# A change to a kernel

A Trainium2 kernel in Tile. Each change is traced through the code before it is run; then its result is given, and at the end why.

## The inputs

From the reference program:

~~~python
D_MODEL = 1024
BATCH = 1
SEQ = 1024
DEPTH = 2
N_EVEN = (DEPTH + 1) // 2
N_ODD = DEPTH // 2
ALPHA = (2.0 * DEPTH) ** 0.25
BETA = (8.0 * DEPTH) ** -0.25
LN_EPS = 1e-5
CONV_DIM = D_MODEL // 2
CONV_WIDTH = 31
SGU_DIM = D_MODEL // 2
SGU_GROUPS = 4
SGU_GROUP_DIM = SGU_DIM // SGU_GROUPS
CHUNK = 128
AB_IN = 2 * CONV_DIM + 2 * SGU_DIM
AB_MIX = CONV_DIM + SGU_DIM
RWKV_HEAD = 64
RWKV_HEADS = D_MODEL // RWKV_HEAD
DECAY_LORA = 64
AAA_LORA = 64
GATE_LORA = 128
GN_EPS = 64e-5
FFN_HIDDEN = -(-8 * D_MODEL // (3 * 256)) * 256
kernel_name = 'hybrid_conv_sgu_rwkv7_deepnorm'
~~~

The reference program's inputs, by name, type and shape:

~~~text
x: float32 [1, 1024, 1024]
ab_w_in: float32 [1, 1024, 2048]
ab_b_in: float32 [1, 2048]
conv_w: float32 [1, 31, 1, 512]
conv_b: float32 [1, 512]
conv_norm_g: float32 [1, 512]
conv_norm_b: float32 [1, 512]
sgu_norm_g: float32 [1, 512]
sgu_norm_b: float32 [1, 512]
sgu_w: float32 [1, 4, 128, 128]
sgu_b: float32 [1, 4, 128]
ab_w_out: float32 [1, 1024, 1024]
ab_b_out: float32 [1, 1024]
rwkv_mu: float32 [1, 6, 1024]
rwkv_w_rkv: float32 [1, 3, 1024, 1024]
rwkv_w0: float32 [1, 1024]
rwkv_w_w1: float32 [1, 1024, 64]
rwkv_w_w2: float32 [1, 64, 1024]
rwkv_a0: float32 [1, 1024]
rwkv_a_w1: float32 [1, 1024, 64]
rwkv_a_w2: float32 [1, 64, 1024]
rwkv_g_w1: float32 [1, 1024, 128]
rwkv_g_w2: float32 [1, 128, 1024]
rwkv_k_k: float32 [1, 1024]
rwkv_k_a: float32 [1, 1024]
rwkv_r_k: float32 [1, 16, 64]
rwkv_ln_g: float32 [1, 1024]
rwkv_ln_b: float32 [1, 1024]
rwkv_w_out: float32 [1, 1024, 1024]
ffn_w_in: float32 [2, 1024, 5632]
ffn_w_out: float32 [2, 2816, 1024]
ln_mix_g: float32 [2, 1024]
ln_mix_b: float32 [2, 1024]
ln_ffn_g: float32 [2, 1024]
ln_ffn_b: float32 [2, 1024]
~~~

## The kernel

This version passes the check below. Parts that the changes do not touch are left out, as marked.

~~~python
from contextlib import ExitStack
import itertools
import math
import concourse.bass as bass
import concourse.tile as tile
from concourse import mybir
from concourse.masks import make_identity
F32 = mybir.dt.float32
F32R = mybir.dt.float32r
F16 = mybir.dt.float16
U8 = mybir.dt.uint8
U32 = mybir.dt.uint32
AF = mybir.ActivationFunctionType
ALU = mybir.AluOpType
PSUM = bass.MemoryType.PSUM
DRAM = bass.MemoryType.DRAM
P = 128
D = 1024
T = 1024
KT = 8
TH = 512
HID = 2816
NHT = HID // P
TAPS = 31
ALPHA = 4.0 ** 0.25
LN_EPS = 1e-5
GN_EPS = 64e-5
CDEC = math.exp(-0.5)
NH = 16
COLS = [("b_in", 12), ("conv_w", TAPS), ("conv_wp", 4 * 32), ("conv_b", 4), ("cn_g", 4), ("cn_b", 4),
        ("mu", 48), ("w0", 8), ("a0", 8), ("k_k", 8), ("k_a", 8), ("r_k", 8),
        ("mix0_g", 8), ("mix0_b", 8), ("ffn0_g", 8), ("ffn0_b", 8), ("mix1_g", 8), ("mix1_b", 8)]
COFF = {}
_o = 0
for _n, _c in COLS:
    COFF[_n] = _o
    _o += _c
NCOLS = _o
ROWS = ["ab_b_out", "mix0_g", "mix0_b", "ffn0_g", "ffn0_b", "mix1_g", "mix1_b", "ffn1_g", "ffn1_b",
        "rln_g", "rln_b"]
HROWS = ["b_v", "sn_g", "sn_b", "sgu_b"]
class Ctx:
    pass
def f(ap):
    return ap.bitcast(F32)
SLOT = 1056
N_ARENA, N_W, N_RAW, N_T = 33, 9, 4, 8
NB_A, NB_B, NB_C = 3, 3, 2
FIRST = 7
LN_A = {3: (0,), 4: (1,), 5: (2,), 6: (3,)}
JP = 4
KEEP = 6
BANKS = "bbbaaacc"
HG = 4
INV = 1
YLATE = 0
ORDER = "CIPCDIPICICCEIPDIEDPPICIPICICIPCI"
SCAN_EARLY = 32
E_EARLY, E_LOAD, E_TURN, E_PER, E_LN = 2, (175, 153, 140, 29), 33, 1, 1
CONV_DVE = (0,)
CONV_PE = (1, 2, 3)
CONV_B = 1
PUMP = dict(dve=5)
TB = 8
def build(tc, xT, xtok, w_ab, w_abv, w_abo, cols, rows, hrows, sguw, f_in, f_out, w_r, w_k, w_v, w_o,
          l_w1, l_a1, l_g1, l_w2, l_a2, l_g2, out, dbg=None):
    nc = tc.nc
    c = Ctx()
    c.tc, c.nc = tc, nc
    c.first_loads = None
    with ExitStack() as es:
        setup(c, es, rows, hrows)
        dram = es.enter_context(tc.tile_pool(name="dram", bufs=1, space=DRAM))
        xres = dram.tile([T, D], F32, name="xres")
        scr = {n: dram.tile([8, P, 8, P], F32, name=f"scr_{n}") for n in ("R", "K", "KN", "KA", "SW")}
        scrv = dram.tile([T, D], F32, name="scr_v")
        scry = dram.tile([T, D], F32, name="scr_y")
        def show(n, tiles):
            if dbg is not None and n in dbg:
                for i, a in enumerate(tiles):
                    nc.sync.dma_start(dbg[n][i * P:(i + 1) * P, :], a)
        res = [dram.tile([T, D], F32, name=f"res{i}") for i in range(2)]
        hscr = dram.tile([NHT, P, T], F32, name="scr_h")
        xc = phase_a(c, xT, xtok, w_ab, w_abv, w_abo, sguw, cols, res[0])
        def masks():
            c.scan = scan_const(c)
        x1 = ffn(c, 0, xc, f_in, f_out, "mix0", "ffn0", res[0], hscr, fp32_out=True, spill=xres, aside=masks)
        if dbg is not None and "b" in dbg:
            nc.sync.dma_start(dbg["b"], xres)
        scan = phase_d(c, scr, scrv, scry, l_g2)
        phase_c(c, x1, scr, scrv, w_r, w_k, w_v, l_w1, l_a1, l_g1, l_w2, l_a2, scan)
        if dbg is not None and "R" in dbg:
            for n in scr:
                nc.sync.dma_start(dbg[n], scr[n])
            nc.sync.dma_start(dbg["V"], scrv)
        xc = phase_e(c, scry, xres, w_o, scan, res[1])
        if dbg is not None and "Y" in dbg:
            nc.sync.dma_start(dbg["Y"], scry)
        ffn(c, 1, xc, f_in, f_out, "mix1", "ffn1", res[1], hscr, final=out)
def setup(c, es, rows, hrows):
    nc, tc = c.nc, c.tc
    const = es.enter_context(tc.tile_pool(name="const", bufs=1))
    c.pool = es.enter_context(tc.tile_pool(name="arena", bufs=1))
    c.psum = es.enter_context(tc.tile_pool(name="psum", bufs=1, space=PSUM))
    c.const = const
    colt = const.tile([P, NCOLS], F32, name="colt")
    c.colt = colt
    c.col = lambda n, i=0: colt[:, COFF[n] + i:COFF[n] + i + 1]
    c.colr = lambda n, i, k: colt[:, COFF[n] + i:COFF[n] + i + k]
    c.row = lambda n: rows[ROWS.index(n):ROWS.index(n) + 1, :]
    c.hrow = lambda n: hrows[HROWS.index(n):HROWS.index(n) + 1, :]
    c.ident = const.tile([P, P], F32, name="ident")
    make_identity(nc, c.ident)
    c.mhalf = const.tile([P, 64], F32, name="mhalf")
    nc.vector.memset(c.mhalf, -0.5)
def big(c, name, dtype=F32, cols=1024):
    t = c.pool.tile([P, SLOT * 4 // mybir.dt.size(dtype)], dtype, name=name, tag="big", bufs=N_ARENA)
    return t[:, 0:cols]
def tmp(c, name, dtype=F32):
    return c.pool.tile([P, 512], dtype, name=name, tag="t", bufs=N_T)
def small(c, shape, name, tag, bufs=4):
    return c.pool.tile(shape, F32, name=name, tag=tag, bufs=bufs)
def bank(c, which, name, shape=None, dtype=F32):
    return c.psum.tile(shape or [P, 512], dtype, name=name, tag="ps" + which,
                       bufs=dict(a=NB_A, b=NB_B, c=NB_C)[which])
def bcast_row(c, row_ap, n, name):
    t = c.pool.tile([P, 1024], F32, name=name, tag="row", bufs=2)
    c.nc.sync.dma_start(t[:, 0:n], row_ap[:, 0:n].to_broadcast([P, n]))
    return t
def raw_load(c, src, n=1024):
    raw = c.pool.tile([P, 1024], F32, name="wraw", tag="wraw", bufs=N_RAW)
    d = c.nc.sync.dma_start(raw[:, 0:n], src)
    if c.first_loads:
        after(c, d, c.first_loads)
    return raw
def load_unit(c, src, arena=False, lo_eng=None):
    nc = c.nc
    raw = raw_load(c, src)
    if arena:
        hi, lo = big(c, "whi", F32R), big(c, "wlo", F32R)
    else:
        hi = c.pool.tile([P, 1024], F32R, name="whi", tag="w", bufs=N_W)
        lo = c.pool.tile([P, 1024], F32R, name="wlo", tag="w", bufs=N_W)
    nc.scalar.copy(hi, raw)
    (lo_eng or nc.vector).tensor_tensor(lo, raw, f(hi), op=ALU.subtract)
    return hi, lo
def split(c, hi, lo, src, on_act=True, eng=None):
    nc = c.nc
    if on_act:
        nc.scalar.copy(hi, src)
    else:
        nc.vector.tensor_copy(hi, src)
    return (eng or nc.vector).tensor_tensor(lo, src, f(hi), op=ALU.subtract)
def pace(c, ins):
    return after(c, ins, c.last_mm)
def after(c, ins, dep):
    c.tc.add_manual_dep(ins.ins, dep.ins.name, mybir.DependencyInfo(
        mybir.DependencyClass.NoSync, mybir.DependencyReason.SCHED_ONLY), reason="pace")
    return ins
def act_half(c, name):
    r = []
    for q in range(4):
        hi = big(c, f"{name}h", F32R).rearrange("p (k t) -> p k t", k=2)
        lo = big(c, f"{name}l", F32R).rearrange("p (k t) -> p k t", k=2)
        r.append((hi, lo))
    return r
def mm3(c, ps, lhs, rhs, start, stop, ls, rs):
    nc = c.nc
    (ah, al), (bh, bl) = lhs, rhs
    nc.tensor.matmul(ps, ls(ah), rs(bh), start=start, stop=False)
    nc.tensor.matmul(ps, ls(ah), rs(bl), start=False, stop=False)
    c.last_mm = nc.tensor.matmul(ps, ls(al), rs(bh), start=False, stop=stop)
def proj_T(c, ps, unit, xs, m=P):
    for k in range(KT):
        mm3(c, ps, unit, xs[k // 2], k == 0, k == KT - 1, lambda w: w[:, k * m:(k + 1) * m],
            lambda a: a[:, k % 2, 0:TH])
def proj_tok(c, ps, units, xs, t, turn=None):
    for k in range(KT):
        mm3(c, ps, xs[k // 2], units[k // 2], k == 0, k == KT - 1, lambda a: a[:, k % 2, t * P:(t + 1) * P],
            lambda w: w[:, (k % 2) * 512:(k % 2) * 512 + 512])
        if turn:
            turn(k)
def norm_stats(c, n):
    return small(c, [P, n // 512, 6], "bst", f"bst{n // 512}")
def norm(c, dst, src, n, st=None, shift=False):
    nc = c.nc
    if st is None:
        st = norm_stats(c, n)
        for i in range(n // 512):
            nc.vector.bn_stats(st[:, i, :], src[:, i * 512:(i + 1) * 512])
    mv = small(c, [P, 2], "bmv", "bmv")
    nc.vector.bn_aggr(mv, st)
# ... lines 193 to 195 left out
    c.last_pow = nc.gpsimd.tensor_tensor(r, ve, c.mhalf[:, 0:1], op=ALU.pow)
    if dst is None and not shift:
        return mv[:, 0:1], r
    nb = small(c, [P, 1], "nb", "nb")
    nc.vector.scalar_tensor_tensor(nb, mv[:, 0:1], -1.0, r, op0=ALU.mult, op1=ALU.mult)
    if dst is None:
        return nb, r
    nc.scalar.activation(dst, src, AF.Identity, bias=nb, scale=r)
def ln_to_T(c, acc, tt, gname, dest, norms, fp32_out=False, st=None):
    nc = c.nc
    norm(c, acc, acc, D, st)
    nc.sync.dma_start(norms[tt * P:(tt + 1) * P, :], acc)
    h, col = tt // 4, (tt % 4) * P
    if not fp32_out:
        xt = dest.x[tt] = big(c, "xt").rearrange("p (k t) -> p k t", k=KT)
    for q in range(2):
        pt = bank(c, "b", "pt", [P, 4, P])
        for j in range(4):
            nc.tensor.transpose(pt[:, j, :], acc[:, (q * 4 + j) * P:(q * 4 + j + 1) * P], c.ident)
        for j in range(4):
            k = q * 4 + j
            d = dest[h][k // 2][:, k % 2, 1 + col:1 + col + P] if fp32_out else xt[:, k, :]
            if j % 2 == 0:
                nc.vector.tensor_scalar(d, pt[:, j, :], c.col(gname + "_g", k), c.col(gname + "_b", k),
                                        op0=ALU.mult, op1=ALU.add)
            else:
                nc.scalar.activation(d, pt[:, j, :], AF.Identity, bias=c.col(gname + "_b", k),
                                     scale=c.col(gname + "_g", k))
        if not fp32_out and h == 0:
            dest.put(c, ("11", "21")[q], tt, xt[:, q * 4:q * 4 + 4, :])
class Seven:
    def __init__(self):
        self.x, self.B = [None] * 8, {}
    def put(self, c, name, t, src):
        if name not in self.B:
            self.B[name] = [tuple(big(c, "xc" + e, F32R).rearrange("p (k t) -> p k t", k=2) for e in "hl")
                            for _ in range(2)]
        s = slice(t % 4 * P, t % 4 * P + P)
        for e, (hi, lo) in enumerate(self.B[name]):
            split(c, hi[:, :, s], lo[:, :, s], src[:, 2 * e:2 * e + 2, :])
    def combine(self, c):
        sub = lambda d, a, b: c.nc.vector.tensor_tensor(d, a, b, op=ALU.subtract)
        x11, x21 = [x[:, 0:4, :] for x in self.x[0:4]], [x[:, 4:8, :] for x in self.x[0:4]]
        x12, x22 = [x[:, 0:4, :] for x in self.x[4:8]], [x[:, 4:8, :] for x in self.x[4:8]]
        for t in range(4):
            t2 = tmp(c, "t2").rearrange("p (k t) -> p k t", k=4)
            sub(x11[t], x12[t], x11[t])
            sub(t2, x22[t], x11[t])
            self.put(c, "t2", t, t2)
            sub(x21[t], x21[t], t2)
        for t in range(4):
            self.put(c, "t1", t, x11[t])
        for t in range(4):
            sub(x12[t], x22[t], x12[t])
            self.put(c, "t3", t, x12[t])
        for name, x in (("t4", x21), ("22", x22)):
            for t in range(4):
                self.put(c, name, t, x[t])
def ln_gain(c, x, rows):
    c.nc.gpsimd.tensor_tensor(x, x, rows[0], op=ALU.mult)
    c.nc.gpsimd.tensor_tensor(x, x, rows[1], op=ALU.add)
def ln_rows(c, name):
    return bcast_row(c, c.row(name + "_g"), D, "g_row"), bcast_row(c, c.row(name + "_b"), D, "b_row")
def phase_a(c, xT, xtok, w_ab, w_abv, w_abo, sguw, cols, res):
    nc = c.nc
    xs, loads = [], []
    def load_x(h, qs=range(4)):
        if len(xs) <= h:
            xs.append(act_half(c, "x"))
        for q in qs:
            raw = big(c, "xraw")
            loads.append(nc.sync.dma_start(raw, xT[h, :, q * 1024:(q + 1) * 1024]))
            if len(loads) > 1:
                after(c, loads[-1], loads[-2])
            split(c, xs[h][q][0], xs[h][q][1], raw.rearrange("p (k t) -> p k t", k=2))
    yin = [None] * 4
    consts = {}
    def load_consts():
        ca, cb, cc = big(c, "ca"), big(c, "cb"), big(c, "cc")
        for d, n in ((ca[:, 0:512], "b_v"), (ca[:, 512:], "sn_g"), (cb[:, 0:512], "sn_b"), (cb[:, 512:], "sgu_b")):
            nc.sync.dma_start(d, c.hrow(n).to_broadcast([P, 512]))
            consts[n] = d
        wsT = cc[:, 0:512].rearrange("p (g t) -> p g t", g=4)
        nc.sync.dma_start(wsT, sguw)
        nc.gpsimd.affine_select(wsT, wsT, pattern=[[0, 4], [1, P]], compare_op=ALU.is_ge, fill=0.0, base=0,
                                channel_multiplier=-1)
        consts["wsT"] = wsT
    acc = [None] * 8
    queue, co = {}, []
    def pump(n=None):
        for k, g in list(queue.items()):
            for _ in range(n or PUMP[k]):
                if next(g, "end") == "end":
                    del queue[k]
                    break
    ready = set()
    done = {(j, h): False for j in range(4) for h in range(2)}
    def drain(h):
        while not all(done[j, h] for j in range(4)):
            pump(1)
    def in_proj():
        for j in range(4):
            if j == 0:
# ... lines 299 to 304 left out
                c.first_loads = loads[FIRST]
            else:
                wv, wg = load_unit(c, w_ab[j]), load_unit(c, w_ab[4 + j])
            for h in range(2):
# ... lines 309 to 312 left out
                proj_T(c, pg, wg, xs[h])
                sg = tmp(c, "sg")
                nc.scalar.activation(sg, pg, AF.Sigmoid, bias=c.col("b_in", 4 + j))
                if j == h == 0:
                    co.extend([[big(c, "co").rearrange("p (k t) -> p k t", k=2) for _ in range(2)] for _ in range(2)])
                    queue.update(dve=conv_dve())
                    nc.vector.tensor_tensor(same, c.ident[:, 0:32], c.ident[:, 32:64], op=ALU.add)
                    nc.vector.tensor_tensor(same, same, c.ident[:, 64:96], op=ALU.add)
                    nc.vector.tensor_tensor(same, same, c.ident[:, 96:128], op=ALU.add)
                if h == 0:
                    yin[j] = big(c, "yin", cols=30 + T + 2)
                    nc.vector.memset(yin[j][:, 0:30], 0.0)
                    nc.vector.memset(yin[j][:, 30 + T:], 0.0)
                nc.vector.scalar_tensor_tensor(yin[j][:, 30 + h * TH:30 + (h + 1) * TH], pv, c.col("b_in", j), sg,
                                               op0=ALU.add, op1=ALU.mult)
                ready.add((j, h))
                pump()
            if j in CONV_PE:
                shifted(j)
            if j - 1 in CONV_PE:
                conv_pe(j - 1)
    same = c.const.tile([P, 32], F32, name="same")
    Y, Wd = {}, {}
    def shifted(j):
        Y[j] = [big(c, "ysh", cols=1052) for _ in range(4)]
        for g in range(4):
            for s_ in range(4):
                nc.sync.dma_start(Y[j][g][32 * s_:32 * s_ + 32, :], yin[j][32 * g:32 * g + 32, s_:s_ + 1052])
        w = small(c, [P, 32], "wtap", "wtap", 2)
        nc.vector.tensor_copy(w, c.colr("conv_wp", j * 32, 32))
        nc.vector.memset(w[96:128, 28:32], 0.0)
        Wd[j] = c.pool.tile([P, 1024], F32, name="wdiag", tag="row", bufs=2)
        nc.vector.tensor_tensor(Wd[j].rearrange("p (b c) -> p b c", c=32), w.unsqueeze(2).to_broadcast([P, 32, 32]),
                                same.unsqueeze(1).to_broadcast([P, 32, 32]), op=ALU.mult)
    def conv_pe(j):
        for h in range(2):
            p = bank(c, "c", "pcv")
            for b in range(TB):
                for g in range(4):
                    c.last_mm = nc.tensor.matmul(
                        p[32 * g:32 * g + 32, :], Wd[j][:, b * P + 32 * g:b * P + 32 * g + 32],
                        Y[j][g][:, h * TH + 4 * b:h * TH + 4 * b + TH], start=b == 0, stop=b == TB - 1,
                        skip_group_check=True)
            nc.scalar.activation(co[h][j // 2][:, j % 2, :], p, AF.Identity, bias=c.col("conv_b", j))
            done[j, h] = True
    def u_proj(j):
        wu = first_u if j == 0 else load_unit(c, w_ab[8 + j])
        for h in range(2):
            pu = bank(c, "a", "pu")
            proj_T(c, pu, wu, xs[h])
            if j == h == 0:
                v_mix(7, v)
            g = tmp(c, "ug")
            nc.scalar.activation(g, pu, AF.Gelu_apprx_tanh, bias=c.col("b_in", 8 + j))
            z = u[h][j // 2][:, j % 2, :]
            nc.vector.tensor_tensor(z, z, g, op=ALU.mult)
            pump()
        if j % 2 == 1:
            for h in range(2):
                split(c, yz[h][2 + j // 2][0], yz[h][2 + j // 2][1], u[h][j // 2])
    def v_proj(tt, units, v):
        p = bank(c, "a", "pvv")
        proj_tok(c, p, units, xs[tt // 4], tt % 4)
        v[tt] = tmp(c, "v")
        nc.vector.tensor_tensor(v[tt], p, consts["b_v"], op=ALU.add)
        nc.scalar.activation(v[tt], v[tt], AF.Gelu_apprx_tanh)
        mean, r = norm(c, None, v[tt], 512)
        nc.vector.scalar_tensor_tensor(v[tt], v[tt], mean, consts["sn_g"], op0=ALU.subtract, op1=ALU.mult)
        nc.vector.scalar_tensor_tensor(v[tt], v[tt], r, consts["sn_b"], op0=ALU.mult, op1=ALU.add)
    def v_mix(tt, v):
        h, t = tt // 4, tt % 4
        p = bank(c, "c", "psv", [P, 4, P])
        for g in range(4):
            nc.tensor.matmul(p[:, g, :], v[tt][:, g * P:(g + 1) * P], consts["wsT"][:, g, :], start=True, stop=True)
        for e in range(2):
            nc.vector.tensor_tensor(u[h][e][:, :, t * P:(t + 1) * P], p[:, 2 * e:2 * e + 2, :],
                                    consts["sgu_b"].rearrange("p (g t) -> p g t", g=4)[:, 2 * e:2 * e + 2, :],
                                    op=ALU.add)
    def taps(j, h):
        return (co[h][j // 2][:, j % 2, :], lambda i: yin[j][:, h * TH + i:h * TH + i + TH],
                lambda i: c.col("conv_w", j * TAPS + i), c.col("conv_b", j))
    def conv_dve():
        for j, h in itertools.product(CONV_DVE, range(2)):
            while (j, h) not in ready:
                yield
            o, src, w, b = taps(j, h)
            pace(c, nc.vector.tensor_scalar(o, src(0), w(0), b, op0=ALU.mult, op1=ALU.add))
            for i in range(1, TAPS):
                yield
                pace(c, nc.vector.scalar_tensor_tensor(o, src(i), w(i), o, op0=ALU.mult, op1=ALU.add))
            done[j, h] = True
            yield
    def conv_norm(tt):
        h, t = tt // 4, tt % 4
        pt = bank(c, "b", "ct", [P, 4, P])
        for j in range(4):
            nc.tensor.transpose(pt[:, j, :], co[h][j // 2][:, j % 2, t * P:(t + 1) * P], c.ident)
        nb, r = norm(c, None, pt.rearrange("p j t -> p (j t)"), 512, shift=True)
        for e in range(2):
            nc.scalar.activation(co[h][e][:, :, t * P:(t + 1) * P], pt[:, 2 * e:2 * e + 2, :], AF.Identity, bias=nb,
                                 scale=r)
    def conv_act(tt):
        h, t = tt // 4, tt % 4
        p2 = bank(c, "b", "ct2", [P, 4, P])
        for j in range(4):
            nc.tensor.transpose(p2[:, j, :], co[h][j // 2][:, j % 2, t * P:(t + 1) * P], c.ident)
        ys = tmp(c, "ys").rearrange("p (j t) -> p j t", j=4)
        for j in range(4):
            nc.scalar.activation(ys[:, j, :], p2[:, j, :], AF.Silu, bias=c.col("cn_b", j), scale=c.col("cn_g", j))
        for e in range(2):
            hi, lo = yz[h][e]
            split(c, hi[:, :, t * P:(t + 1) * P], lo[:, :, t * P:(t + 1) * P], ys[:, 2 * e:2 * e + 2, :])
    xc = Seven()
    def ln(tt):
        ln_to_T(c, acc[tt], tt, "mix0", xc, res)
# ... lines 428 to 432 left out
    for tt in range(8):
# ... lines 434 to 470 left out
    for tt in range(8):
# ... lines 472 to 482 left out
    for tt in range(4, 8):
        ln(tt)
    return xc
def ffn(c, layer, xc, f_in, f_out, before, lnname, res, hscr, fp32_out=False, final=None, spill=None, aside=None):
    nc = c.nc
    def block(src):
        t_ = c.pool.tile([P, 1024], F32R, name="wb", tag="w", bufs=N_W)
        hi, lo = t_[:, 0:512], t_[:, 512:1024]
        split(c, hi, lo, src)
        return hi, lo
    def prod(ps, w, name, start=False):
        for k in range(4):
            (ah, al), (bh, bl) = w, xc.B[name][k // 2]
            for i, (a_, b_) in enumerate(((ah, bh), (ah, bl), (al, bh))):
                c.last_mm = nc.tensor.matmul(ps, a_[:, k * P:(k + 1) * P], b_[:, k % 2, :],
                                             start=start and k == i == 0, stop=False, skip_group_check=True)
    done = {}
    def first(j, raw):
        keep_ = big(c, "p1")
        p1, sg = keep_[:, 0:512], keep_[:, 512:1024]
        px = bank(c, "a", "px")
        prod(px, block(raw[:, 0:512]), "11", True)
        nc.scalar.copy(p1, px)
        yield
        prod(px, block(raw[:, 512:1024]), "21")
        nc.scalar.activation(sg, px, AF.Silu)
        done[j] = p1, sg
        yield
    def hidden(j):
        raw, rup = raw_load(c, f_in[layer, 2 * j]), raw_load(c, f_in[layer, 2 * j + 1])
        half = None
        if j not in done:
            half = first(j, raw)
            next(half)
        a11, a12, a21, a22 = raw[:, 0:512], raw[:, 512:1024], rup[:, 0:512], rup[:, 512:1024]
        sums = [c.pool.tile([P, 1024], F32, name="sums", tag="row", bufs=2) for _ in range(2)]
        s1, s3, s2, s4 = [t_[:, e * 512:(e + 1) * 512] for t_ in sums for e in range(2)]
        nc.vector.tensor_tensor(s1, a21, a22, op=ALU.add)
        nc.vector.tensor_tensor(s2, s1, a11, op=ALU.subtract)
        nc.vector.tensor_tensor(s3, a11, a21, op=ALU.subtract)
        nc.vector.tensor_tensor(s4, a12, s2, op=ALU.subtract)
        py, pz = bank(c, "b", "py"), bank(c, "c", "pz")
        prod(py, block(s2), "t2", True)
        if half is None:
            p1 = done[j][0]
            u2 = tmp(c, "u2")
            nc.vector.tensor_tensor(u2, py, p1, op=ALU.add)
            prod(pz, block(s1), "t1", True)
            prod(py, block(s3), "t3")
        u3 = tmp(c, "u3")
        if half is not None:
            prod(pz, block(s1), "t1", True)
            next(half)
            p1 = done[j][0]
            u2 = tmp(c, "u2")
            nc.vector.tensor_tensor(u2, py, p1, op=ALU.add)
            prod(py, block(s3), "t3")
        p1, sg = done.pop(j)
        hf = big(c, "hf")
        nc.vector.tensor_tensor(u3, py, p1, op=ALU.add)
        nc.vector.tensor_tensor(u3, pz, u3, op=ALU.add)
        prod(py, block(a22), "t4")
        up = tmp(c, "up")
        nc.vector.tensor_tensor(up, py, p1, op=ALU.add)
        nc.vector.tensor_tensor(hf[:, 0:512], up, sg, op=ALU.mult)
        prod(pz, block(s4), "22")
        nc.vector.tensor_tensor(u2, pz, u2, op=ALU.add)
        nc.scalar.activation(u2, u2, AF.Silu)
        nc.vector.tensor_tensor(hf[:, 512:1024], u3, u2, op=ALU.mult)
        nc.sync.dma_start(hscr[j], hf)
    acc, dest, kept = [None] * 8, [], {}
    def load_hidden(i):
        raw = raw_load(c, hscr[i])
        hi, lo = big(c, "hh", F32R), big(c, "hl", F32R)
        split(c, hi, lo, raw)
        return hi, lo
    def down(n):
# ... lines 560 to 562 left out
        def mm(tt, i, hs, w):
            if i == 0:
                ps[tt] = bank(c, BANKS[tt], "pd")
            mm3(c, ps[tt], hs, w, i == 0, i == NHT - 1, lambda y: y[:, tt * P:(tt + 1) * P], lambda w_: w_)
            if i == NHT - 1:
                if n == 0:
                    st[tt] = norm_stats(c, D)
                nc.vector.scalar_tensor_tensor(acc[tt][:, s], acc[tt][:, s], ALPHA, ps[tt], op0=ALU.mult, op1=ALU.add)
                nc.vector.bn_stats(st[tt][:, n, :], acc[tt][:, s])
        def load(i):
            hs = kept[i] if i in kept else load_hidden(i)
            if n == 0 and i in tail:
                kept[i] = hs
            return hs, block(raw_load(c, f_out[layer, i][:, s], 512)[:, 0:512])
# ... lines 577 to 585 left out
        if n:
            ops = [load(i) for i in tail]
            for tt in range(8):
                for i, (hs, w) in zip(tail, ops):
                    mm(tt, i, hs, w)
                if final is not None:
                    ln_out(tt)
                elif tt > 1:
# ... lines 594 to 598 left out
    def ln_out(tt):
        a, rows_ = acc[tt], slice(tt * P, (tt + 1) * P)
        mean, r = norm(c, None, a, D, st[tt])
        if tt < 7:
            nb = small(c, [P, 1], "nb", "nb")
            nc.vector.scalar_tensor_tensor(nb, mean, -1.0, r, op0=ALU.mult, op1=ALU.mult)
        for n in range(2):
            s = slice(n * 512, (n + 1) * 512)
            if n == 0 and tt < 7:
                nc.scalar.activation(a[:, s], a[:, s], AF.Identity, bias=nb, scale=r)
                nc.gpsimd.tensor_tensor(a[:, s], a[:, s], g_row[:, s], op=ALU.mult)
                nc.gpsimd.tensor_tensor(a[:, s], a[:, s], b_row[:, s], op=ALU.add)
            else:
                nc.vector.scalar_tensor_tensor(a[:, s], a[:, s], mean, g_row[:, s], op0=ALU.subtract, op1=ALU.mult)
                nc.vector.scalar_tensor_tensor(a[:, s], a[:, s], r, b_row[:, s], op0=ALU.mult, op1=ALU.add)
            (nc.sync if n else nc.scalar).dma_start(final[rows_, s], a[:, s])
    def ln(tt):
        a = acc[tt]
        if tt % 4 == 0:
            if fp32_out:
                dest.append([big(c, "x1", cols=1056).rearrange("p (k t) -> p k t", k=2) for _ in range(4)])
                for q in range(4):
                    first = dest[-1][q][:, :, 0:1]
                    if tt == 0:
                        nc.vector.memset(first, 0.0)
                    else:
                        nc.vector.tensor_copy(first, dest[0][q][:, :, TH:TH + 1])
            else:
                dest.append(act_half(c, "xf"))
        ln_to_T(c, a, tt, lnname, dest, spill, fp32_out=fp32_out, st=st[tt])
    for j in range(JP):
        for _ in first(j, raw_load(c, f_in[layer, 2 * j])):
            pass
        if j == 0:
            xc.combine(c)
    for j in range(NHT):
        hidden(j)
        if j == 1 and aside:
            aside()
    rows_ = ln_rows(c, before)
    down(0)
    if final is not None:
        g_row, b_row = ln_rows(c, lnname)
    down(1)
    return dest
def phase_c(c, x1, scr, scrv, w_r, w_k, w_v, l_w1, l_a1, l_g1, l_w2, l_a2, scan):
    nc = c.nc
    sel2 = c.scan.sel2
    ghid = c.ghid = [big(c, f"ghid{i}", F32R) for i in range(2)]
    def spill(n, k, h, src):
        dst = scr[n][4 * h:4 * h + 4, :, k, :].rearrange("c p t -> p c t")
        nc.sync.dma_start(dst, src.rearrange("p (c t) -> p c t", c=4))
    c.omu = c.const.tile([P, 48], F32, name="omu")
    nc.vector.tensor_scalar(c.omu, c.colr("mu", 0, 48), -1.0, 1.0, op0=ALU.mult, op1=ALU.add)
    jobs = []
    def add(gen, steps):
        jobs.append([gen, steps])
    def step(left=1):
        n = -(-sum(j[1] for j in jobs) // (left + 1))
        for _ in range(n):
            if next(jobs[0][0], "end") == "end":
                assert jobs[0][1] == 1
            jobs[0][1] -= 1
            if not jobs[0][1]:
                jobs.pop(0)
    def flush():
        while jobs:
            step(0)
    def mix(h, i, r):
        for k in range(KT):
            if k % 2 == 0:
                r.append((big(c, "xih", F32R).rearrange("p (k t) -> p k t", k=2),
                          big(c, "xil", F32R).rearrange("p (k t) -> p k t", k=2)))
            x = x1[h][k // 2][:, k % 2, :]
            t_ = tmp(c, "xit")
            nc.scalar.activation(t_, x[:, 0:TH], AF.Copy, scale=c.col("mu", i * 8 + k))
            hi, lo = r[k // 2]
            nc.vector.scalar_tensor_tensor(t_, x[:, 1:1 + TH], c.omu[:, i * 8 + k:i * 8 + k + 1], t_, op0=ALU.mult,
# ... lines 677 to 680 left out
    def heavy(h, i):
        r = []
        add(mix(h, i, r), KT)
        return r
    def light(h, i, src, m, func, out):
        pair = m == 64
        def steps():
            r = []
            if pair:
                u = c.pool.tile([P, 1024], F32R, name="whl", tag="w", bufs=N_W).rearrange("p (k e m) -> p k e m", k=KT, e=2)
# ... lines 691 to 695 left out
            def mm(k):
                if pair:
                    nc.tensor.matmul(p, u[:, k].rearrange("p e m -> p (e m)"), r[k // 2][0][:, k % 2, 0:TH],
                                     start=k == 0, stop=k == KT - 1, skip_group_check=True)
                    nc.tensor.matmul(p[0:m, :], u[:, k, 0, :], r[k // 2][1][:, k % 2, 0:TH],
                                     start=False, stop=k == KT - 1, skip_group_check=True)
                else:
                    mm3(c, p[0:m, :], u, r[k // 2], k == 0, k == KT - 1, lambda w: w[:, k * m:(k + 1) * m],
                        lambda a: a[:, k % 2, 0:TH])
# ... lines 705 to 723 left out
    def unit2(src):
        raw = raw_load(c, src)
        u = c.pool.tile([P, 1024], F32R, name="whl", tag="w", bufs=N_W)
        nc.scalar.copy(u, raw)
        nc.vector.tensor_tensor(u[64:], raw[64:], f(u[64:]), op=ALU.subtract)
        return u
    def lora2(u, hid, k):
        p = bank(c, "c", "pl")
        s = slice(k * P, (k + 1) * P)
        nc.tensor.matmul(p, u[:, s], hid[0], start=True, stop=False)
        c.last_mm = nc.tensor.matmul(p, u[0:64, s], hid[1], start=False, stop=True)
        return p
    def low_rank(h):
        hid = []
        for n in range(2):
            t_ = c.pool.tile([P, 1024], F32R, name="hid", tag="row", bufs=2)
            hid.append((t_[:, 0:512], t_[0:64, 512:1024]))
        light(h, 1, l_w1, 64, AF.Tanh, hid[0])
        add(w_steps(h, hid[0]), KT)
        light(h, 4, l_a1, 64, None, hid[1])
        return hid[1]
    def w_steps(h, hw):
        uw = unit2(l_w2)
        for k in range(KT):
            p = lora2(uw, hw, k)
            sw = sp()
            nc.scalar.activation(sw, p, AF.Sigmoid, bias=c.col("w0", k))
            spill("SW", k, h, sw)
            if k < KT - 1:
                yield
    def gate(h):
        light(h, 5, l_g1, P, AF.Sigmoid, [g[:, h * TH:(h + 1) * TH] for g in ghid])
# ... lines 756 to 805 left out
    def do_r(h, xi, rest=None):
        for k in range(KT):
            p = bank(c, "a", "pr")
            proj_T(c, p, load_unit(c, w_r[k]), xi)
            r = sp()
            nc.scalar.copy(r, p)
            spill("R", k, h, r)
            if rest and k == 0:
                rest()
            step(KT - 1 - k)
    def do_v(h, xi, rest=None, turn=None):
        for n in range(2):
            units = [load_unit(c, w_v[n, q]) for q in range(4)]
            for t in range(4):
# ... lines 820 to 824 left out
                nc.sync.dma_start(scrv[tt * P:(tt + 1) * P, n * 512:(n + 1) * 512], v)
                if rest and n == t == 0:
                    rest()
                step(7 - n * 4 - t)
# ... lines 829 to 845 left out
    turns = itertools.islice(scan, SCAN_EARLY)
    do_v(1, xv, turn=lambda k: k % 2 and next(turns, None))
def level_view(ap, m, second):
    v = ap.rearrange("p h (b e m) -> p h b e m", e=2, m=m)
    return v[:, :, :, 1 if second else 0, :]
def scan_const(c):
    nc, const = c.nc, c.const
    s = Ctx()
    PR = HG // 2
    s.sel2 = const.tile([P, 2], F32, name="sel2")
    nc.gpsimd.memset(s.sel2, 1.0)
    nc.gpsimd.affine_select(s.sel2, s.sel2, pattern=[[-64, 2]], compare_op=ALU.is_ge, fill=0.0, base=0,
                            channel_multiplier=1)
    nc.gpsimd.affine_select(s.sel2, s.sel2, pattern=[[64, 2]], compare_op=ALU.is_ge, fill=0.0, base=63,
                            channel_multiplier=-1)
    s.ident16 = const.tile([P, P], F16, name="ident16")
    nc.vector.tensor_copy(s.ident16, c.ident)
    s.rst = const.tile([P, PR, P], F32, name="rst")
    nc.vector.memset(s.rst, 1.0)
    nc.vector.memset(s.rst[:, :, 0:1], 0.0)
    s.mA = const.tile([P, 4, P], U8, name="mA")
    mtmp = lambda n: c.pool.tile([P, 1024], F32, name="mtmp", tag="row", bufs=2)[:, 0:n]
    ta = mtmp(512).rearrange("p (a t) -> p a t", a=4)
    nc.gpsimd.memset(ta, 1.0)
    for i in range(4):
        nc.gpsimd.affine_select(ta[:, i, :], ta[:, i, :], pattern=[[1, P]], compare_op=ALU.is_ge, fill=0.0,
                                base=-(i % 2), channel_multiplier=-1)
    nc.gpsimd.tensor_copy(s.mA, ta)
    s.mT, s.mTT = {}, {}
    m = 1
    while m < P:
        nb = P // (2 * m)
        for which in (0, 1):
            t_ = mtmp(P)
            nc.gpsimd.memset(t_, 1.0)
            v = t_.rearrange("p (b e m) -> p b e m", e=2, m=m)
            lo_, hi_ = (-m, 2 * m - 1) if which == 0 else (0, m - 1)
            nc.gpsimd.affine_select(v, v, pattern=[[-2 * m, nb], [0, 2], [0, m]], compare_op=ALU.is_ge,
                                    fill=0.0, base=lo_, channel_multiplier=1)
            nc.gpsimd.affine_select(v, v, pattern=[[2 * m, nb], [0, 2], [0, m]], compare_op=ALU.is_ge,
                                    fill=0.0, base=hi_, channel_multiplier=-1)
            nc.gpsimd.memset(v[:, :, 1 - which, :], 0.0)
            d = const.tile([P, HG, 64], U8, name=f"mk{m}_{which}")
            nc.gpsimd.tensor_copy(d.rearrange("p h (b m) -> p h b m", m=m),
                                  v[:, :, which, :].unsqueeze(1).to_broadcast([P, HG, nb, m]))
            (s.mTT if which else s.mT)[m] = d
        m *= 2
    s.rkb = const.tile([P, 8, 2], F32, name="rkb")
    nc.vector.memset(s.rkb, 0.0)
    nc.vector.tensor_copy(s.rkb[0:64, :, 0], c.colr("r_k", 0, 8)[0:64, :])
    nc.vector.tensor_copy(s.rkb[64:128, :, 1], c.colr("r_k", 0, 8)[64:128, :])
    return s
class Ring:
    def __init__(self, c, name, n, count, dtype=F32):
        self.bufs, self.i = [], 0
        per = SLOT * 4 // mybir.dt.size(dtype) // n
        while len(self.bufs) < count:
            t = big(c, name, dtype, cols=per * n)
            for k in range(min(per, count - len(self.bufs))):
                self.bufs.append(t[:, k * n:(k + 1) * n])
    def __call__(self):
        r = self.bufs[self.i % len(self.bufs)]
        self.i += 1
        return r
def phase_d(c, scr, scrv, scry, l_g2):
    nc, tc, sc = c.nc, c.tc, c.scan
    NG = NH // HG
    PR = HG // 2
    W = PR * P
    NA = INV + 2
    A4 = lambda a: a.rearrange("p (a t) -> p a t", a=4)
    A2 = lambda a: a.rearrange("p (a t) -> p a t", a=PR)
    AH = lambda a: a.rearrange("p (h t) -> p h t", h=HG)
    flat = lambda a: a.rearrange("p a b -> p (a b)")
    ghid, R1 = c.ghid, {}
    def rings(plan, n, dtype=F32):
        pool, at = Ring(c, plan[0][0], n, sum(k for _, k in plan), dtype).bufs, 0
        for name, k in plan:
            r = Ring.__new__(Ring)
            r.bufs, r.i = pool[at:at + k], 0
            at += k
            R1[name] = r
# ... lines 928 to 938 left out
    at = [big(c, "AT") for _ in range(NA * HG // 2)]
    AT = [[A4(at[(b * HG + h) // 2][:, (h % 2) * 512:(h % 2) * 512 + 512]) for h in range(HG)] for b in range(NA)]
    for i, t_ in enumerate(at):
# ... lines 942 to 948 left out
    S = [None] * NG
    fresh = [True]
    def keep(ins):
        if fresh[0]:
            pace(c, ins)
        fresh[0] = False
        c.last_mm = ins
    def mm(*a, **k):
        keep(nc.tensor.matmul(*a, **k))
    def tr(*a):
        keep(nc.tensor.transpose(*a))
# ... lines 960 to 1032 left out
        for nm, src in (("ktm", u.kt), ("btm", u.bt)):
# ... lines 1034 to 1052 left out
    def inverse(u):
        L, Tm, Tt = u.L, u.Tm, u.Tt
        v4 = lambda a, m: a.rearrange("p h (b m) -> p h b m", m=m)
        for m in (2, 4, 8, 16, 32, 64):
            G = AH(R1["G"]())
# ... lines 1058 to 1077 left out
    def chain(u, nxt):
        g, ch = u.g, u.ch
        A, S0 = u.AT, S[g]
# ... lines 1081 to 1083 left out
        def add(name, p, l, r):
            mm(p, l, r, start=name not in begun, stop=False, skip_group_check=True)
            begun.add(name)
        def tri(name, p, a, x):
            for e in range(2):
                r = slice(e * 64, e * 64 + 64)
                mm(p[r], a[:, r], x, start=(name, e) not in begun and name not in begun, stop=False,
                   skip_group_check=True)
                begun.add((name, e))
        def outer(name, p, a, x):
            for h in range(HG):
                e, k = h % 2, h // 2
                r = slice(e * 64, e * 64 + 64)
                mm(p[r, k, :], a[:, k, r], hs(x, h), start=(name, e) not in begun, stop=False, skip_group_check=True)
                begun.add((name, e))
# ... lines 1099 to 1123 left out
        U = R1["U"]()
        nc.scalar.copy(U, p1)
        yield
        py = bank(c, "a", "py")[:, 0:W]
# ... lines 1128 to 1178 left out
    def through(gen):
        for _ in gen:
            pass
# ... lines 1182 to 1186 left out
    def store(u):
        nc.sync.dma_start(scry[u.ch * P:(u.ch + 1) * P, u.g * W:(u.g + 1) * W], u.y)
# ... lines 1189 to 1217 left out
def phase_e(c, scry, xres, w_o, scan, res):
    nc = c.nc
    acc, xc, ys, st = [None] * 8, Seven(), [None] * 8, [None] * 8
    def last_unit():
        raw, r = raw_load(c, w_o[0, 3]), ([], [])
        for e in range(2):
            src = raw[:, e * 512:(e + 1) * 512]
            for lst, nm in zip(r, ("hi", "lo")):
                lst.append(tmp(c, "wq" + nm, F32R))
            split(c, r[0][e], r[1][e], src)
        return r
# ... lines 1229 to 1244 left out
    def mmh(tt, n, b):
        p = bank(c, b, "po")
        for k in range(KT):
            mm3(c, p, ys[tt], units[n][k // 2], k == 0, k == KT - 1, lambda y_: y_[:, k, :],
                lambda w: w[k % 2] if isinstance(w, list) else w[:, (k % 2) * 512:(k % 2) * 512 + 512])
            yield
        an = acc[tt][:, n * 512:(n + 1) * 512]
        nc.vector.scalar_tensor_tensor(an, an, ALPHA, p, op0=ALU.mult, op1=ALU.add)
        nc.vector.bn_stats(st[tt][:, n, :], an)
    def ln(tt):
        ln_to_T(c, acc[tt], tt, "mix1", xc, res, st=st[tt])
    def early():
        for tt in range(E_EARLY):
            if tt == 0:
                yield from get_y(tt, "c")
            if tt + 1 < E_EARLY:
                yield from get_y(tt + 1, "c")
            yield from mmh(tt, 0, "c")
    def through(gen):
        for _ in gen:
            pass
    total = 32 * sum(ORDER.count(s) for s in "CIP") - SCAN_EARLY
    rows_ = [big(c, "g_row"), c.pool.tile([P, 1024], F32, name="b_row", tag="w", bufs=N_W)]
# ... lines 1268 to 1284 left out
    for h in range(2):
        for tt in range(4 * h, 4 * h + 4):
# ... lines 1287 to 1293 left out
        for tt in range(4 * h, 4 * h + 4):
# ... lines 1295 to 1297 left out
        for tt in range(4 * h + 4 - E_LN, 4 * h + 4):
            ln(tt)
    return xc
def layout(i):
    import numpy as np
    A = lambda n: np.ascontiguousarray(np.asarray(i[n]))
    x = A("x")[0]
    o = {}
    o["xT"] = np.ascontiguousarray(x.reshape(2, TH, KT, P).transpose(0, 3, 2, 1)).reshape(2, P, KT * TH)
    o["xtok"] = x
    def stat(w, n):
        return np.ascontiguousarray(w.reshape(KT, P, n, P).transpose(2, 1, 0, 3)).reshape(n, P, KT * P)
    def mov(w):
        return np.ascontiguousarray(w.reshape(4, 2, P, 512).transpose(0, 2, 1, 3)).reshape(4, P, 1024)
    w = A("ab_w_in")[0]
    o["w_ab"] = stat(w[:, :1536], 12)
    o["w_abv"] = mov(w[:, 1536:])
    o["w_abo"] = A("ab_w_out")[0].reshape(KT, P, D)
    colv = lambda v: v.reshape(-1, P).T
    def taps_by_four(w):
        w = np.concatenate([w, w[-1:]]).reshape(TB, 4, 4, 4, 32)
        return w.transpose(1, 4, 2, 0, 3).reshape(P, 4 * TB * 4)
    b = A("ab_b_in")[0]
    vec = {"b_in": colv(b[:1536]),
           "conv_w": A("conv_w")[0, :, 0, :P].T,
           "conv_wp": taps_by_four(A("conv_w")[0, :, 0, :]), "conv_b": colv(A("conv_b")[0]), "cn_g": colv(A("conv_norm_g")[0]), "cn_b": colv(A("conv_norm_b")[0]),
           "mu": A("rwkv_mu")[0].reshape(6 * 8, P).T, "w0": colv(A("rwkv_w0")[0]), "a0": colv(A("rwkv_a0")[0]),
           "k_k": colv(A("rwkv_k_k")[0]), "k_a": colv(A("rwkv_k_a")[0]), "r_k": colv(A("rwkv_r_k")[0].reshape(-1))}
    for l in range(2):
        vec[f"mix{l}_g"], vec[f"mix{l}_b"] = colv(A("ln_mix_g")[l]), colv(A("ln_mix_b")[l])
        vec[f"ffn{l}_g"], vec[f"ffn{l}_b"] = colv(A("ln_ffn_g")[l]), colv(A("ln_ffn_b")[l])
    o["cols"] = np.ascontiguousarray(np.concatenate([vec[n] for n, _ in COLS], axis=1))
    rv = {"ab_b_out": A("ab_b_out")[0], "rln_g": A("rwkv_ln_g")[0], "rln_b": A("rwkv_ln_b")[0]}
    for l in range(2):
        rv[f"mix{l}_g"], rv[f"mix{l}_b"] = A("ln_mix_g")[l], A("ln_mix_b")[l]
        rv[f"ffn{l}_g"], rv[f"ffn{l}_b"] = A("ln_ffn_g")[l], A("ln_ffn_b")[l]
    o["rows"] = np.ascontiguousarray(np.stack([rv[n] for n in ROWS]))
    o["hrows"] = np.ascontiguousarray(np.stack([b[1536:], A("sgu_norm_g")[0], A("sgu_norm_b")[0],
                                                A("sgu_b")[0].reshape(-1)]))
    o["sguw"] = np.ascontiguousarray(A("sgu_w")[0].transpose(2, 0, 1))
    fi = A("ffn_w_in").reshape(2, KT, P, 2, NHT, P).transpose(0, 4, 3, 2, 1, 5)
    o["f_in"] = np.ascontiguousarray(fi).reshape(2, 2 * NHT, P, KT * P)
    o["f_out"] = A("ffn_w_out").reshape(2, NHT, P, D)
    wr = A("rwkv_w_rkv")[0]
    o["w_r"], o["w_k"] = stat(wr[0], 8), stat(wr[1], 8)
    o["w_v"] = np.stack([mov(wr[2][:, :512]), mov(wr[2][:, 512:])])
    wo = A("rwkv_w_out")[0]
    o["w_o"] = np.stack([mov(wo[:, :512]), mov(wo[:, 512:])])
    def l1(w):
        m = w.shape[1]
        t_ = w.reshape(KT, P, m).transpose(1, 0, 2).reshape(P, KT * m)
        return np.ascontiguousarray(np.concatenate([t_] * (1024 // (KT * m)), axis=1))
    o["l_w1"], o["l_a1"], o["l_g1"] = l1(A("rwkv_w_w1")[0]), l1(A("rwkv_a_w1")[0]), l1(A("rwkv_g_w1")[0])
    dup = lambda w: np.ascontiguousarray(np.concatenate([w, w], axis=0))
    o["l_w2"], o["l_a2"] = dup(A("rwkv_w_w2")[0]), dup(A("rwkv_a_w2")[0])
    o["l_g2"] = A("rwkv_g_w2")[0]
    return o
def kernel(**inputs):
# ... lines 1356 to 1360 left out
    for n, a in layout(inputs).items():
        arrays[f"in_{n}_dram"] = a
        args[n] = nc.dram_tensor(f"in_{n}_dram", a.shape, mybir.dt.from_np(a.dtype), kind="ExternalInput").ap()
    args["out"] = nc.dram_tensor("out_0_dram", (T, D), F32, kind="ExternalOutput").ap()
# ... lines 1365 to 1369 left out
~~~

## The check

Each version is built for the chip and then run in the instruction-level simulator with its race detector on. The run must end, and the outputs must be finite and agree with the reference within bounds. A version can fail by a data race, a semaphore race, a deadlock, NaN or inf, wrong values, a read of memory that it has not written, or a refusal by the build. The simulator fills memory that was never written with NaN and refuses most reads of bytes that still belong to an earlier tile. Tile gives a tile its slot at its first write; tiles of one tag take their slots in the order in which the code first writes them, while other ready work may be reordered; a deadlock over slots is found when the kernel is built.

## Change 1, to the kernel above

~~~diff
--- before.py
+++ after.py
@@ -27,7 +27,7 @@
 GN_EPS = 64e-5
 CDEC = math.exp(-0.5)
 NH = 16
-COLS = [("b_in", 12), ("conv_w", TAPS), ("conv_wp", 4 * 32), ("conv_b", 4), ("cn_g", 4), ("cn_b", 4),
+COLS = [("b_in", 12), ("conv_w", 2 * TAPS), ("conv_wp", 2 * 32), ("conv_b", 4), ("cn_g", 4), ("cn_b", 4),
         ("mu", 48), ("w0", 8), ("a0", 8), ("k_k", 8), ("k_a", 8), ("r_k", 8),
         ("mix0_g", 8), ("mix0_b", 8), ("ffn0_g", 8), ("ffn0_b", 8), ("mix1_g", 8), ("mix1_b", 8)]
 COFF = {}
@@ -57,8 +57,8 @@
 ORDER = "CIPCDIPICICCEIPDIEDPPICIPICICIPCI"
 SCAN_EARLY = 32
 E_EARLY, E_LOAD, E_TURN, E_PER, E_LN = 2, (175, 153, 140, 29), 33, 1, 1
-CONV_DVE = (0,)
-CONV_PE = (1, 2, 3)
+CONV_DVE = (0, 1)
+CONV_PE = (2, 3)
 CONV_B = 1
 PUMP = dict(dve=5)
 TB = 8
@@ -207,50 +207,52 @@
     nc.sync.dma_start(norms[tt * P:(tt + 1) * P, :], acc)
     h, col = tt // 4, (tt % 4) * P
     if not fp32_out:
-        xt = dest.x[tt] = big(c, "xt").rearrange("p (k t) -> p k t", k=KT)
+        if tt % 2 == 0:
+            for q in range(2):
+                dest.x[q][tt // 2] = big(c, "xt").rearrange("p (u k t) -> p u k t", u=2, k=4)
     for q in range(2):
         pt = bank(c, "b", "pt", [P, 4, P])
         for j in range(4):
             nc.tensor.transpose(pt[:, j, :], acc[:, (q * 4 + j) * P:(q * 4 + j + 1) * P], c.ident)
         for j in range(4):
             k = q * 4 + j
-            d = dest[h][k // 2][:, k % 2, 1 + col:1 + col + P] if fp32_out else xt[:, k, :]
+            d = dest[h][k // 2][:, k % 2, 1 + col:1 + col + P] if fp32_out else dest.x[q][tt // 2][:, tt % 2, j, :]
             if j % 2 == 0:
                 nc.vector.tensor_scalar(d, pt[:, j, :], c.col(gname + "_g", k), c.col(gname + "_b", k),
                                         op0=ALU.mult, op1=ALU.add)
             else:
                 nc.scalar.activation(d, pt[:, j, :], AF.Identity, bias=c.col(gname + "_b", k),
                                      scale=c.col(gname + "_g", k))
-        if not fp32_out and h == 0:
-            dest.put(c, ("11", "21")[q], tt, xt[:, q * 4:q * 4 + 4, :])
+        if not fp32_out and h == 0 and tt % 2:
+            dest.put(c, ("11", "21")[q], tt // 2, dest.x[q][tt // 2])
 class Seven:
     def __init__(self):
-        self.x, self.B = [None] * 8, {}
-    def put(self, c, name, t, src):
+        self.x, self.B = [[None] * 4, [None] * 4], {}
+    def put(self, c, name, u, src):
         if name not in self.B:
             self.B[name] = [tuple(big(c, "xc" + e, F32R).rearrange("p (k t) -> p k t", k=2) for e in "hl")
                             for _ in range(2)]
-        s = slice(t % 4 * P, t % 4 * P + P)
+        s = slice(u % 2 * 256, u % 2 * 256 + 256)
         for e, (hi, lo) in enumerate(self.B[name]):
-            split(c, hi[:, :, s], lo[:, :, s], src[:, 2 * e:2 * e + 2, :])
+            v = lambda a: a[:, :, s].rearrange("p k (u t) -> p u k t", u=2)
+            split(c, v(hi), v(lo), src[:, :, 2 * e:2 * e + 2, :])
     def combine(self, c):
         sub = lambda d, a, b: c.nc.vector.tensor_tensor(d, a, b, op=ALU.subtract)
-        x11, x21 = [x[:, 0:4, :] for x in self.x[0:4]], [x[:, 4:8, :] for x in self.x[0:4]]
-        x12, x22 = [x[:, 0:4, :] for x in self.x[4:8]], [x[:, 4:8, :] for x in self.x[4:8]]
-        for t in range(4):
-            t2 = tmp(c, "t2").rearrange("p (k t) -> p k t", k=4)
-            sub(x11[t], x12[t], x11[t])
-            sub(t2, x22[t], x11[t])
-            self.put(c, "t2", t, t2)
-            sub(x21[t], x21[t], t2)
-        for t in range(4):
-            self.put(c, "t1", t, x11[t])
-        for t in range(4):
-            sub(x12[t], x22[t], x12[t])
-            self.put(c, "t3", t, x12[t])
+        (x11, x12), (x21, x22) = [(x[0:2], x[2:4]) for x in self.x]
+        for u in range(2):
+            t2 = big(c, "t2").rearrange("p (u k t) -> p u k t", u=2, k=4)
+            sub(x11[u], x12[u], x11[u])
+            sub(t2, x22[u], x11[u])
+            self.put(c, "t2", u, t2)
+            sub(x21[u], x21[u], t2)
+        for u in range(2):
+            self.put(c, "t1", u, x11[u])
+        for u in range(2):
+            sub(x12[u], x22[u], x12[u])
+            self.put(c, "t3", u, x12[u])
         for name, x in (("t4", x21), ("22", x22)):
-            for t in range(4):
-                self.put(c, name, t, x[t])
+            for u in range(2):
+                self.put(c, name, u, x[u])
 def ln_gain(c, x, rows):
     c.nc.gpsimd.tensor_tensor(x, x, rows[0], op=ALU.mult)
     c.nc.gpsimd.tensor_tensor(x, x, rows[1], op=ALU.add)
@@ -339,7 +341,7 @@
             for s_ in range(4):
                 nc.sync.dma_start(Y[j][g][32 * s_:32 * s_ + 32, :], yin[j][32 * g:32 * g + 32, s_:s_ + 1052])
         w = small(c, [P, 32], "wtap", "wtap", 2)
-        nc.vector.tensor_copy(w, c.colr("conv_wp", j * 32, 32))
+        nc.vector.tensor_copy(w, c.colr("conv_wp", (j - 2) * 32, 32))
         nc.vector.memset(w[96:128, 28:32], 0.0)
         Wd[j] = c.pool.tile([P, 1024], F32, name="wdiag", tag="row", bufs=2)
         nc.vector.tensor_tensor(Wd[j].rearrange("p (b c) -> p b c", c=32), w.unsqueeze(2).to_broadcast([P, 32, 32]),
@@ -629,8 +631,7 @@
     for j in range(JP):
         for _ in first(j, raw_load(c, f_in[layer, 2 * j])):
             pass
-        if j == 0:
-            xc.combine(c)
+    xc.combine(c)
     for j in range(NHT):
         hidden(j)
         if j == 1 and aside:
@@ -864,8 +865,8 @@
     nc.vector.memset(s.rst, 1.0)
     nc.vector.memset(s.rst[:, :, 0:1], 0.0)
     s.mA = const.tile([P, 4, P], U8, name="mA")
-    mtmp = lambda n: c.pool.tile([P, 1024], F32, name="mtmp", tag="row", bufs=2)[:, 0:n]
-    ta = mtmp(512).rearrange("p (a t) -> p a t", a=4)
+    mtmp = tmp(c, "mtmp")
+    ta = mtmp.rearrange("p (a t) -> p a t", a=4)
     nc.gpsimd.memset(ta, 1.0)
     for i in range(4):
         nc.gpsimd.affine_select(ta[:, i, :], ta[:, i, :], pattern=[[1, P]], compare_op=ALU.is_ge, fill=0.0,
@@ -876,7 +877,7 @@
     while m < P:
         nb = P // (2 * m)
         for which in (0, 1):
-            t_ = mtmp(P)
+            t_ = mtmp[:, 0:P]
             nc.gpsimd.memset(t_, 1.0)
             v = t_.rearrange("p (b e m) -> p b e m", e=2, m=m)
             lo_, hi_ = (-m, 2 * m - 1) if which == 0 else (0, m - 1)
@@ -1315,12 +1316,12 @@
     o["w_abo"] = A("ab_w_out")[0].reshape(KT, P, D)
     colv = lambda v: v.reshape(-1, P).T
     def taps_by_four(w):
-        w = np.concatenate([w, w[-1:]]).reshape(TB, 4, 4, 4, 32)
-        return w.transpose(1, 4, 2, 0, 3).reshape(P, 4 * TB * 4)
+        w = np.concatenate([w, w[-1:]]).reshape(TB, 4, 2, 4, 32)
+        return w.transpose(1, 4, 2, 0, 3).reshape(P, 2 * TB * 4)
     b = A("ab_b_in")[0]
     vec = {"b_in": colv(b[:1536]),
-           "conv_w": A("conv_w")[0, :, 0, :P].T,
-           "conv_wp": taps_by_four(A("conv_w")[0, :, 0, :]), "conv_b": colv(A("conv_b")[0]), "cn_g": colv(A("conv_norm_g")[0]), "cn_b": colv(A("conv_norm_b")[0]),
+           "conv_w": A("conv_w")[0, :, 0, :2 * P].reshape(TAPS, 2, P).transpose(2, 1, 0).reshape(P, 2 * TAPS),
+           "conv_wp": taps_by_four(A("conv_w")[0, :, 0, 2 * P:]), "conv_b": colv(A("conv_b")[0]), "cn_g": colv(A("conv_norm_g")[0]), "cn_b": colv(A("conv_norm_b")[0]),
            "mu": A("rwkv_mu")[0].reshape(6 * 8, P).T, "w0": colv(A("rwkv_w0")[0]), "a0": colv(A("rwkv_a0")[0]),
            "k_k": colv(A("rwkv_k_k")[0]), "k_a": colv(A("rwkv_k_a")[0]), "r_k": colv(A("rwkv_r_k")[0].reshape(-1))}
     for l in range(2):
~~~

### Trace

1. The hunks, in order.
 - `COLS`: `conv_w` goes from 31 to 62 columns and `conv_wp` from 128 to 64.
 - `CONV_DVE` becomes `(0, 1)` and `CONV_PE` becomes `(2, 3)`. Channel block 1 moves from TensorE to VectorE, touching `yin[1]`, `co`, `queue` and `done`.
 - `ln_to_T`: the `xt` tiles (tag `big`) are now made in pairs at even `tt`, one per `q`, each holding two token tiles. `put` runs at odd `tt`.
 - `Seven`: `x` becomes two lists of four, `put` takes 256 columns, and `combine` loops over two pairs. `t2` moves from tag `t` to tag `big`.
 - `shifted`: the `conv_wp` column index becomes `(j - 2) * 32`.
 - `ffn`: `xc.combine(c)` moves from after the first trip of the `JP` loop to after all four.
 - `scan_const`: one `tmp` tile of tag `t` replaces the many `mtmp` tiles of tag `row`.
 - `layout`: repacking of `conv_w` and `conv_wp`.

2. Tap columns. Does `c.col("conv_w", j * TAPS + i)` find tap i of channel block j? The source is `[31, 256]`, reshaped to `(31, 2, 128)` and transposed `(2, 1, 0)`, giving `[p, j, tap]`. For j=1, i=30 the column is 61, the last of 62. The index agrees with the layout.

3. PE taps. `w` of `[32, 256]` is reshaped `(8, 4, 2, 4, 32)` as (b, s, j, g, c). After `transpose(1, 4, 2, 0, 3)` the row is 32s+c and the column is j*32+b*4+g. `shifted(2)` reads columns 0 to 31 and `shifted(3)` reads 32 to 63. `Wd` multiplies block b*4+g by `same`, and `conv_pe` takes `b * P + 32 * g`, which is (b*4+g)*32. The fourth tap of b=7 is the padded one, and rows 96 to 127 of columns 28 to 31 are zeroed. The values hold.

4. Convolution on VectorE. `conv_dve` visits (0,0), (0,1), (1,0), (1,1) and yields until `(j, h) in ready`. `yin[1]` is filled in trip j=1 before `ready.add`. The output `co[h][0][:, 1, :]` gets its first write from `tensor_scalar`. `drain(h)` pumps until all four `done[j, h]` are set. `conv_pe(2)` comes in trip 3 of `in_proj`. The call for j=3 is in a part left out, but it was needed before as well and its condition is unchanged. No missing writer shows here.

5. `ln_to_T` and `put`. At tt=0 two tiles are made, `dest.x[0][0]` and `dest.x[1][0]`. tt=0 writes `[:, 0, j, :]` and tt=1 writes `[:, 1, j, :]`. At tt=1 `put(c, "11", 0, ...)` has both halves written. In `put`, u=0 gives columns 0 to 255 and u=1 gives 256 to 511. The view `p k (u t) -> p u k t` of `[P, 2, 256]` is `[P, 2, 2, 128]`, matching `src[:, :, 2e:2e+2, :]`. That is partitions plus three dims, with a unit inner step, in SBUF, for ScalarE and VectorE. Token order inside `B` is as before. Arithmetic in `combine`: x11 becomes x12-x11, t2 becomes x22-(x12-x11), x21 becomes x21-t2, and x12 becomes x22-x12. These are the same sums as in the old text.

6. `mtmp`. One `tmp` tile is reused for `ta` and then for 14 masks, all on GpSimd. Each reuse rewrites it after `tensor_copy` has read it, and Tile tracks those accesses on one tile. `[P, 512]` covers both uses. It holds one of 8 slots of tag `t`, which the two or three live `u2`, `u3` and `up` tiles leave room for.

7. Arena slots in `ffn`: do the moved `combine` and the new tile lives fit in `N_ARENA` = 33? The old code first, as a calibration. `Seven.B` has seven names (11, 21, t2, t1, t3, t4, 22) of four `big` tiles each, 28 in all. `x` held 8 tiles, with x11 and x21 sharing four and x12 and x22 sharing four. One `p1` tile existed when `combine` ran. At t4: 20 + 4 + 8 + 1 = 33. At 22: 24 + 4 + 4 + 1 = 33, because the first four `x` tiles were done after t4. Afterwards three more `p1` make 28 + 4 = 32, and `hf` makes 33. The old order fitted exactly.

8. The new order, with four `p1` tiles live before `combine`.
 - Start: 11 and 21 (8), x (8), p1 (4) = 20.
 - t2 stage: 4 tiles of B plus at most 2 of `t2`, 26.
 - t1 stage: the `t2` temporaries go, 24 + 4 = 28. The two x11 tiles are then done.
 - t3 stage: 26 + 4 = 30. The two x12 tiles are then done, 28.
 - t4 stage: 28 + 4 = 32. The two x21 tiles are then done, 30.
 - 22 stage: 30 + 4 = 34.
 The last stage passes 33 if nothing leaves during it.

9. Can a tile leave during stage 22? Live before it are 24 tiles of B, 4 `p1` and `x22[0]`, `x22[1]`; 3 slots are free. `put(c, "22", 0, x22[0])` writes, for e=0, `hi` (31) and `lo` (32), and for e=1, `hi` (33). The next write is `tensor_tensor(lo, src, f(hi))` for e=1, whose `lo` needs a 34th slot. `x22[0]` is read by that very instruction, so it cannot be released first. `x22[1]` is read only at u=1, and those reads fill the same four tiles.

10. Could a `p1` leave first? `done[j]` keeps `p1, sg` until `hidden(j)`. The last read of `sg` for j=0 is `tensor_tensor(hf[:, 0:512], up, sg, ...)`, whose `hf` is itself a `big` tile. Its first write comes after the blocked `lo` in code order, so it cannot take a slot before it. No `p1` is freed.

11. Could B tiles of 11 or 21 leave? `hidden(j)` for j = 4 to 21 has `half = first(j, raw)`, which reads "11" and "21". t2, t1, t3 and t4 are read by every `hidden`. All 24 stay. Any further arena tile that an omitted line keeps would only raise the count.

12. The order of stages t4 and 22 is fixed by `for name, x in (("t4", x21), ("22", x22))`, and slots of one tag follow code order, so reordering other ready work cannot help. The wait is circular: `lo` waits for `x22[0]`, whose release waits for `lo`. `x22[1]` and the `p1` tiles wait for later instructions behind the same slot.

13. Weighing: taps, layout, views and masks close. The arena shortage is one slot, certain on every schedule, and appears in layer 0's `ffn` when slots are given out at build time. Arena use in the omitted parts of `phase_a` and `phase_e` could only add a fault of the same sort. The forecast is a slot deadlock.

Verdict before the run: it deadlocks (chance of passing: 5 in 100).

### Result

The version deadlocked.

~~~text
DeadlockException: Deadlock detected!
Tile xcl_2854 (needed by I-2858, InstTensorTensor from kernel.py::153) is waiting for a slot of tag 'big' of pool 'arena' (bufs=33); all of that tag's slots are held by p1_2651, p1_2687, p1_2723, p1_2759, xch_2250, xch_2252, xch_2267, xch_2269, xch_2796, xch_2798, xch_2813, xch_2815, xch_2826, xch_2828, xch_2839, xch_2841, xch_2851, xch_2853, xcl_2251, xcl_2253, xcl_2268, xcl_2270, xcl_2797, xcl_2799, xcl_2814, xcl_2816, xcl_2827, xcl_2829, xcl_2840, xcl_2842, xcl_2852, xt_2535, xt_2599.
Tile pz_3179 (needed by I-3200, InstMatmult from kernel.py::499) is waiting for a slot of tag 'psc' of pool 'psum' (bufs=2); all of that tag's slots are held by pz_2874, pz_2974.
Tile wraw_3636 (needed by I-3637, InstDMACopy from kernel.py::132) is waiting for a slot of tag 'wraw' (without tag= or offset=, a tile's tag is its name) of pool 'arena' (bufs=4); all of that tag's slots are held by wraw_3368, wraw_3370, wraw_3502, wraw_3504.
Tile sums_3524 (needed by I-3526, InstTensorTensor from kernel.py::522) is waiting for a slot of tag 'row' of pool 'arena' (bufs=2); all of that tag's slots are held by sums_3390, sums_3391.
Tile up_3246 (needed by I-3247, InstTensorTensor from kernel.py::548) is waiting for a slot of tag 't' of pool 'arena' (bufs=8); all of that tag's slots are held by u2_2890, u2_2990, u2_3195, u3_2922, u3_3022, u3_3227, up_2941, up_3041.
Tile wb_3429 (needed by I-3430, InstTensorCopy from kernel.py::150) is waiting for a slot of tag 'w' of pool 'arena' (bufs=9); all of that tag's slots are held by wb_2944, wb_3044, wb_3197, wb_3249, wb_3297, wb_3312, wb_3331, wb_3349, wb_3414.
If the tiles on a line above must be live at the same time, raise bufs= for their tag or give some of them another tag.
  line 1366, in kernel: with tile.TileContext(nc) as tc:
~~~

## Trying a fix

Steps 8 to 12 found this fault. The 33 holders are four `p1`, 27 `xch`/`xcl` tiles of B, and `xt_2535` and `xt_2599`; `xcl_2854` is the 34th. The moved `xc.combine(c)` set it off, so the repair runs it while only three `p1` live.

~~~diff
--- before.py
+++ after.py
@@ -632,5 +632,6 @@
         for _ in first(j, raw_load(c, f_in[layer, 2 * j])):
             pass
-    xc.combine(c)
+        if j == JP - 2:
+            xc.combine(c)
     for j in range(NHT):
         hidden(j)
~~~

With three `p1` live, the peaks of the stages are 25, 29, 29, 31 and, for "22", 24 + 3 + 2 + 4 = 33, which fits exactly. The two `x22` tiles then leave, the fourth `p1` makes 32 and `hf` 33, as before the change. The first three products need only "11" and "21". The main risk is hidden behind the fault: paired `xt` tiles take one slot more at even `tt`, likely felt in `phase_e`, whose arena lines are partly left out. Chance of passing: 75 in 100.

The patched version passed the check.

The run confirms that `combine` fits at `j == JP - 2`, with three `p1` live, and that `phase_e` holds the paired `xt` tiles, a risk that the forecast guessed at over left-out lines; the patched version was not run on a chip. By step 8's count the forecast's second peak is too high: 23 + 4 = 27, not 29. The patch cures the fault for the check. It gives up running all four trips of `first` before `combine`.

## Why change 1 failed

Tiles of one tag share its `bufs` slots, and a tile gets its slot at its first write. An instruction that reads an old tile while its output needs a new one must hold both. The section on the check gives the rule on slots, and the message names the waiting tile and its 33 holders. In the passing kernel `combine` ran at `j == 0`, with one `p1` live, and its last name reached exactly `N_ARENA`.

On a chip. The build stops while the instructions are being ordered, so no program exists and nothing reaches a chip.

The trace in hindsight. Steps 8 to 10 decided it, with the blocked instruction named exactly as the message has it.

Step 6 is right about the 14 masks, their engine and the rewrites, but its count of "two or three live `u2`, `u3` and `up` tiles" covers one `hidden` call only: the message shows eight such tiles holding tag `t` (three `u2`, three `u3`, two `up`), from three calls held up behind the blocked write. Its conclusion about room stands all the same: `mtmp` is first written before the `u2` of `hidden(2)` in code order and is not among the holders, so it had got a slot and given it back.

The result settles the arena sum. The patched version settles, in the simulator, the tap layout, the `put` views and the shared `mtmp` tile, all unchanged there. Step 4 leaned on left-out lines of `phase_a`, where `conv_pe(3)` must be called: the loop of `in_proj` reaches only `conv_pe(2)`.

To carry over. When a call that allocates is moved past a loop whose tiles stay live, recount the tag's slots at each stage of that call, including the last instruction that still reads an old tile while its output needs a new one.
